# A change to a kernel

A Trainium2 kernel in raw Bass. Each change is traced through the code before it is run; then its result is given, and at the end why.

## The inputs

From the reference program:

~~~python
D_MODEL = 1024
BATCH = 1
SEQ = 512
DEPTH = 2
DEC_BATCH = 8
DEC_SEQ = 8
PAST_LEN = 2048
PAGE_SIZE = 128
N_MIXERS = 2
N_MLSTM = (DEPTH + 1) // 2
N_SWA = DEPTH // 2
MLSTM_HEADS = 4
MLSTM_DV = D_MODEL // MLSTM_HEADS
MLSTM_DK = MLSTM_DV // 2
MLSTM_CHUNK = 64
SWA_HEAD_DIM = 64
SWA_HEADS = D_MODEL // SWA_HEAD_DIM
SWA_KV_HEADS = 4
SWA_GROUP = SWA_HEADS // SWA_KV_HEADS
WINDOW = 128
ROT_DIM = SWA_HEAD_DIM // 4
ROPE_THETA = 500000.0
D_FF = 2816
CONV_W = 3
EPS = 1e-6
kernel_name = 'hybrid_mlstm_swa_convglu_step'
_drawn_inputs = setup_inputs
def setup_inputs(seed: int = 0) -> dict:
    key = jax.random.key(seed)
    ks = jax.random.split(key, 24)
    f32 = jnp.float32
    nrm = lambda k, shape, s: jax.random.normal(k, shape, f32) * s
    w_buf = min(WINDOW, PAST_LEN)
    mlstm_in_width = 2 * MLSTM_HEADS * MLSTM_DK + 2 * MLSTM_HEADS * MLSTM_DV + 2 * MLSTM_HEADS
    swa_in_width = (SWA_HEADS + 2 * SWA_KV_HEADS) * SWA_HEAD_DIM
    b_gates = jnp.concatenate([
        nrm(ks[0], (N_MLSTM, MLSTM_HEADS), 0.1),
        3.0 + nrm(ks[1], (N_MLSTM, MLSTM_HEADS), 0.1)], axis=-1)
    return {
        'x_prompt': nrm(ks[2], (BATCH, SEQ, D_MODEL), 1.0),
        'x_sample': nrm(ks[3], (DEC_BATCH, DEC_SEQ, D_MODEL), 1.0),
        'state_mlstm_C': nrm(ks[4], (N_MLSTM, DEC_BATCH, MLSTM_HEADS, MLSTM_DK, MLSTM_DV), 0.1),
        'state_mlstm_n': nrm(ks[5], (N_MLSTM, DEC_BATCH, MLSTM_HEADS, MLSTM_DK), 0.5),
        'state_mlstm_m': nrm(ks[6], (N_MLSTM, DEC_BATCH, MLSTM_HEADS), 1.0),
        'cache_swa_k': nrm(ks[7], (N_SWA, DEC_BATCH, w_buf, SWA_KV_HEADS, SWA_HEAD_DIM), 1.0),
        'cache_swa_v': nrm(ks[8], (N_SWA, DEC_BATCH, w_buf, SWA_KV_HEADS, SWA_HEAD_DIM), 1.0),
        'state_ffn_conv': nrm(ks[9], (DEPTH, DEC_BATCH, CONV_W - 1, D_FF), 1.0),
        'norm_mix': 1.0 + nrm(ks[10], (DEPTH, D_MODEL), 0.02),
        'norm_ffn': 1.0 + nrm(ks[11], (DEPTH, D_MODEL), 0.02),
        'w_mlstm_in': nrm(ks[12], (N_MLSTM, D_MODEL, mlstm_in_width), D_MODEL ** -0.5),
        'b_mlstm_gates': b_gates,
        'mlstm_head_norm': 1.0 + nrm(ks[13], (N_MLSTM, MLSTM_HEADS * MLSTM_DV), 0.02),
        'w_mlstm_out': nrm(ks[14], (N_MLSTM, MLSTM_HEADS * MLSTM_DV, D_MODEL), (MLSTM_HEADS * MLSTM_DV) ** -0.5),
        'w_swa_qkv': nrm(ks[15], (N_SWA, D_MODEL, swa_in_width), D_MODEL ** -0.5),
        'swa_q_norm': 1.0 + nrm(ks[16], (N_SWA, SWA_HEAD_DIM), 0.02),
        'swa_k_norm': 1.0 + nrm(ks[17], (N_SWA, SWA_HEAD_DIM), 0.02),
        'swa_sinks': nrm(ks[18], (N_SWA, SWA_HEADS), 0.5),
        'w_swa_out': nrm(ks[19], (N_SWA, SWA_HEADS * SWA_HEAD_DIM, D_MODEL), (SWA_HEADS * SWA_HEAD_DIM) ** -0.5),
        'w_ffn_up': nrm(ks[20], (DEPTH, D_MODEL, 2 * D_FF), D_MODEL ** -0.5),
        'ffn_conv_w': nrm(ks[21], (DEPTH, CONV_W, D_FF), CONV_W ** -0.5),
        'ffn_conv_b': nrm(ks[22], (DEPTH, D_FF), 0.02),
        'w_ffn_down': nrm(ks[23], (DEPTH, D_FF, D_MODEL), D_FF ** -0.5),
    }
def setup_inputs(seed=0):
    import zlib
    import numpy as np
    out = dict(_drawn_inputs(seed))
    spreads = {}
    factors = {'mlstm_head_norm': 4.544,
     'swa_q_norm': 8.0,
     'swa_k_norm': 2.834,
     'swa_sinks': 64.0,
     'ffn_conv_b': 4.068}
    for name, (base, spread) in spreads.items():
        noise = np.random.default_rng([zlib.crc32(name.encode()), seed]).standard_normal(out[name].shape)
        drawn = base * np.exp(spread * noise) if base else spread * noise
        out[name] = __import__('jax').numpy.asarray(drawn.astype(out[name].dtype))
    for name, factor in factors.items():
        out[name] = (out[name] * factor).astype(out[name].dtype)
    return out
~~~

## The kernel

This version passes the check below. Parts that the changes do not touch are left out, as marked.

~~~python
import concourse.bass as bass
from concourse import mybir
from contextlib import ExitStack
D = 1024
SEQ = 512
NB, TB = 8, 8
NS = NB * TB
T = SEQ + NS
HALF = T // 2
KD = D // 128
FF = 2816
KF = FF // 128
TT = 5
ROWS = [128, 128, 128, 128, NS]
MH, DK, DV = 4, 128, 256
# ... lines 16 to 58 left out
CONST = [("ident", 128), ("ones", 128), ("eps", 1), ("sel", 4 * 128), ("cmask", 128), ("bmask", NS), ("blk", NB),
# ... lines 60 to 70 left out
NFIRST = COFF["sel"][0]
def build(nc, I, O):
# ... lines 73 to 75 left out
    with ctx:
# ... lines 77 to 101 left out
        three = sb("three", [128, TT * DV + T])
        sqsum, rstd = three[:, 0:T], three[:, TT * DV:]
# ... lines 104 to 119 left out
        vM = sb("vM", [128, TT, MH, DV + 1], into=ph)
        so = sb("so", [128, 4, T], into=ph)
        C0 = sb("C0", [128, 2, NB, DV], into=ph)
# ... lines 123 to 126 left out
        sel16 = sb("sel16", [68, 4 * 128], bf16, into=ph)
# ... lines 128 to 148 left out
        Cst = sb("Cst", [128, 2, 4, DV + 1], into=ph)
        w4 = sb("w4", [128, 2, SEQ], into=ph)
        ws64 = sb("ws64", [NS, MH, NS], into=ph)
        wsP = sb("wsP", [NS, MH, 128], into=ph)
        qr = sb("qr", [128, 2, SEQ - 128], into=ph)
# ... lines 154 to 162 left out
        ftok = three[:, 0:TT * DV].rearrange("p (a b) -> p a b", a=TT)
        stat = sb("stat", [128, 4, TT], into=ph)
# ... lines 165 to 170 left out
        both = ExitStack()
# ... lines 172 to 219 left out
        val1 = C[:, COFF["sel"][0]:COFF["sel"][0] + T]
# ... lines 221 to 228 left out
        PS = ctx.enter_context(nc.psum_tensor("PS", [128, 8, 512], f32))
# ... lines 230 to 256 left out
        hsem = {s: sem("head_" + s) for s in ("r", "d", "s", "ss", "es", "ws", "nraw", "nq", "q", "e", "w", "kwm", "u", "c", "num", "cs", "csi",
# ... lines 258 to 282 left out
        def split_act(act, n, freed=None, inc=1):
            num, slot, turn = n
# ... lines 285 to 287 left out
            elif not (isinstance(num, int) and num < RING):
                act.wait_ge(unit_used, num - (RING - 1))
            nc.scalar.activation(wH[:, slot, :], stage[:, slot, :], ACT.Copy, scale=WSCALE).then_inc(hi_ready, inc)
        def split_dve(dve, n, inc=1):
            num, slot, turn = n
            dve.wait_ge(hi_ready, num + inc)
# ... lines 294 to 323 left out
        def down_bank(g, bank=None):
            p, j = divmod(g, BLOCKS)
            return PS[:, 4 * (p % 2) + (BANK[j] if bank is None else bank), 0:HALF]
        def block_high(act, L, g):
# ... lines 328 to 342 left out
            nc.scalar.activation(blk[:, g % RING, 0, :], WEIGHT[j], ACT.Copy, scale=WSCALE).then_inc(hi_ready, 1)
        def block_low(dve, L, g):
            num = block_num(L, g)
            dve.wait_ge(hi_ready, num + 1)
# ... lines 347 to 368 left out
        def n2_high(act, L, i):
# ... lines 370 to 373 left out
            nc.scalar.activation(sH[:, 0:WQ], stage[:, 1, 0:WQ], ACT.Copy, scale=WSCALE).then_inc(hi_ready, 1)
# ... lines 375 to 378 left out
        def s34_high(act, L, i):
# ... lines 380 to 383 left out
            nc.scalar.activation(sH[:, WQ:3 * WQ], stage[:, 1, :], ACT.Copy, scale=WSCALE).then_inc(hi_ready, 2)
# ... lines 385 to 433 left out
        def keep_block(act, L, g):
# ... lines 435 to 444 left out
            nc.scalar.activation(val[row][:, a:a + HALF], down_bank(g), ACT.Copy).then_inc(ff["copied"], 1)
# ... lines 446 to 484 left out
        def fm_unit(pe, n, ks, xs, out, first, last, k_wait=None, done=True, at=0):
            num, slot, _ = n
            pe.wait_ge(lo_ready, num + 1)
# ... lines 488 to 529 left out
        def act_tile(act, name, i, row, m, buf):
            act.wait_ge(res[name][0], m + 1 + SX[name])
            nc.scalar.activation(zH[:, m, :], xT[:, m, :], ACT.Copy, scale=pd[:, m, row:row + 1]).then_inc(nrm["hi"], 1)
            act.wait_ge(res[name][1], m + 1)
            nc.scalar.activation(ntmp[:, buf, :], xT[:, m, :], ACT.Square).then_inc(nrm["tmp"], 1)
# ... lines 535 to 541 left out
        def pair_scaled(act, L, k):
# ... lines 543 to 546 left out
            for q in range(2):
                m = nc.scalar.activation(zz[:, 2 * q:2 * q + 2, :], halves(xT[:, k + KQ * q, :]), ACT.Copy,
# ... lines 549 to 561 left out
        def t_high(act, L, k):
            act.wait_ge(turned_x["sum"], 4 * L + k + 1)
            nc.scalar.activation(newTH[:, :, k, :], tt4[:, :, :], ACT.Copy).then_inc(turned_x["high"], 1)
# ... lines 565 to 730 left out
        def act_stripe(act, r, a=0, b=4, n=0):
            m, _ = done_order(r)
            act.wait_ge(ytr, r + 1 + n)
            nc.scalar.activation(ytok[:, a:b, 128 * m:128 * (m + 1)],
                                 PS[:, stripe_banks(r, n)[0], 128 * a:128 * b].rearrange("p (a t) -> p a t", t=128),
                                 ACT.Copy).then_inc(yA, 1)
# ... lines 737 to 741 left out
        def act_ffn(act, L):
# ... lines 743 to 756 left out
            def hidden_raw(i):
                act.wait_ge(ff["h32"], KF * L + 2 * i + 2)
                nc.scalar.activation(hidH[:, i, 0:3, :], h4[:, 1:4, :], ACT.Copy).then_inc(mix["raw"], 1)
            def hidden_turned(i):
                act.wait_ge(mix["sum"], KH * L + i + 1)
                nc.scalar.activation(hidH[:, i, 3:7, :], tmix, ACT.Copy).then_inc(mix["high"], 1)
            def keep(i, which):
# ... lines 764 to 767 left out
                nc.scalar.activation(val[row][:, a:a + HALF], up_psum(0), ACT.Copy).then_inc(ff["copied"], 1)
# ... lines 769 to 829 left out
            def norm_tile(r):
                m, adds = done_order(r)
                act.wait_ge(added, adds)
                nc.scalar.activation(zH[:, m, :], xT[:, m, :], ACT.Copy, scale=pd[:, m, 1:2]).then_inc(nrm["hi"], 1)
                act.wait_ge(down_sq, r + 1)
                nc.scalar.activation(ntmp[:, r % 2, :], xT[:, m, :], ACT.Square).then_inc(nrm["tmp"], 1)
            for g in range(PAIRS * BLOCKS):
                p, j = divmod(g, BLOCKS)
                keep_block(act, L, g)
                if L and g == 0:
                    act.wait_ge(ctr, 1)
                    for lay in range(2):
                        nc.scalar.activation(crow[:, lay, :], PS[0:CONV_ROWS, 4 + lay, :], ACT.Copy).then_inc(cin, 1)
# ... lines 843 to 1121 left out
        def group_evac(act, g):
# ... lines 1123 to 1125 left out
            if kind == "cache":
                J, b = divmod(4 * args, NB)
                m = nc.scalar.activation(KcT[:, J, b:b + 4, :], ps, ACT.Copy)
            elif kind == "q":
                c, tt = args
                if tt < 4:
                    m = nc.scalar.activation(qTT[:, c, :, 128 * tt:128 * (tt + 1)], ps, ACT.Copy, scale=qwT[:, 0:1])
                else:
                    m = nc.scalar.activation(qS[:, c, :, :].rearrange("p b (g t) -> p g b t", t=TB),
                                             ps[:, :, 0:NS].rearrange("p g (b t) -> p g b t", t=TB), ACT.Copy,
                                             scale=qwT[:, 0:1])
            else:
                m = nc.scalar.activation(kTT[:, :, 128 * args:128 * args + ROWS[args]], ps[:, 0:2, 0:ROWS[args]],
                                         ACT.Copy)
            m.then_inc(asem["trA"], 1)
        def st_of(x):
            return x % 4 if ITEMS[x][0] >= 0 else 4 + ITEMS[x][1]
        LATE_SPLIT = NI - 1
        DEFERRED = 0
        def late(x):
            return ITEMS[x][0] < 0 or x < DEFERRED
        def lates(x):
            return sum(late(y) for y in range(x))
        def last_late(x):
            return max((y for y in range(x) if late(y)), default=None)
        def qkv_part(c, tt, part):
            src, cols = tm_parts(tt)[part]
            c0 = 512 * QKV[c]
            if c == 0:
                return src, qtok[0:ROWS[tt], tt, c0 + cols.start:c0 + cols.stop], cols
            dst = qtok[0:ROWS[tt], tt, c0:c0 + 512].rearrange("p (g a d) -> p a g d", a=2, d=HD)
            if tt < TT - 1:
                return src.rearrange("p (a g d) -> p a g d", a=2, d=HD), dst, cols
            return src.rearrange("p (g d) -> p g d", d=HD), dst[:, part], cols
        def score_banks(x):
            return 2 * (x % 2)
        def out_of(x):
            n, J, hp = ITEMS[x]
            if n >= 0:
                return (PS[:, 7 if late(x) else 6, 0:256].rearrange("p (a q) -> p a q", a=2),
                        (lambda h: h[:, 4 * J + hp:4 * J + hp + 3:2, 128 * n:128 * (n + 1)]))
            return (PS[:, 7, 0:256].rearrange("p (i k t) -> p i k t", i=4, t=TB),
# ... lines 1168 to 1173 stand in the diff
        def x_tile(a, tt):
            return a[:, :, 128 * tt:128 * tt + ROWS[tt]]
        def x_turned(tt):
            return PS[:, 2 * (tt % 4):2 * (tt % 4) + 2, :].rearrange("p a (k t) -> p (a k) t", t=128)[:, :, 0:ROWS[tt]]
        @block.tensor
        def _(pe):
            pe.wait_ge(dI, 16)
            pe.wait_ge(dD, 16 * 3)
            for k in range(KD):
                m = nc.tensor.transpose(PS[:, 6, 5 * k:5 * (k + 1)], rowsD[:, 128 * k:128 * (k + 1)], ident[0:5, 0:5])
            m.then_inc(pd_tr, 1)
            def keep_busy(tt, bank, n):
                for k in range(n):
                    nc.tensor.transpose(PS[:, bank, 128 * (k % 4):128 * (k % 4 + 1)],
                                        xtok[:, tt, 128 * k:128 * (k + 1)], ident)
            for tt in range(TT):
                if tt == 2:
                    keep_busy(0, 4, 5)
                if tt == 3:
                    pe.wait_ge(pd_in, 1)
                    keep_busy(0, 6, 8)
                if tt == 4:
                    pe.wait_ge(xA, 1)
                    keep_busy(0, 0, 6)
                pe.wait_ge(dX[tt], 16)
                r = ROWS[tt]
                for k in range(KD):
                    m = nc.tensor.transpose(PS[:, 2 * (tt % 4) + k // 4, 128 * (k % 4):128 * (k % 4) + r],
                                            xtok[0:r, tt, 128 * k:128 * (k + 1)], ident[0:r, 0:r])
                m.then_inc(x_tr, 1)
            def first_unit():
                pe.wait_ge(xA, 2)
                pe.wait_ge(lo_ready, 1)
                for hf in range(2):
# ... lines 1208 to 1281 left out
            for c in range(2):
                if c:
                    gate_columns()
                for u in range(4):
                    if c:
                        keys_turn(u)
                    num, slot, _ = unit("v", c, u)
                    pe.wait_ge(lo_ready, num + 1)
# ... lines 1290 to 1292 left out
                        rows = ROWS[tt]
                        for kk in range(2):
                            for a, b in THREE:
                                m = tm_product(tt, (hnH, hnL)[b][:, 2 * u + kk, 128 * tt:128 * tt + rows],
                                               (wH, wL)[a][:, slot, 512 * kk:512 * (kk + 1)],
                                               u == 0 and kk == 0 and (a, b) == THREE[0],
                                               u == 3 and kk == 1 and (a, b) == THREE[2])
                        if tt == TT - 1:
                            m.then_inc(unit_used, 1)
                        elif u == 3:
                            m.then_inc(tile_done["v"], 1)
            keys_turn(4)
            def gate_tile(t):
                if t == 0:
                    pe.wait_ge(gsem["kw"], 4)
                elif t % 2:
                    pe.wait_ge(free["o"], t)
                else:
                    pe.wait_ge(hsem["csi"], t)
                fm_unit(pe, unit("o", t // 4, t % 4), range(KD), normed, pair(3), True, True)
            def sample_weights():
                pe.wait_ge(free["v"], TT + 10)
                pe.wait_ge(gsem["kts"], 1)
                for h in range(MH):
                    nc.tensor.matmul(PS[0:NS, 3, NS * h:NS * (h + 1)], sel16[:, 128 * h:128 * h + NS],
                                     R16[:, SEQ:T], start=(h == 0), stop=False, skip_group_check=True)
                for h in range(MH):
                    nc.tensor.matmul(PS[0:NS, 3, NS * h:NS * (h + 1)], ident16[0:NS, 0:NS], bm16[:, :],
                                     start=False, stop=(h == MH - 1), skip_group_check=True)
                for h in range(MH):
                    m = nc.tensor.matmul(PS[0:NS, 3, 256 + NS * h:256 + NS * (h + 1)], kT[:, h, SEQ:T],
                                         qT[:, h, SEQ:T], start=False, stop=True, skip_group_check=True)
                m.then_inc(hsem["ss"], 1)
                for h in range(MH):
# ... lines 1327 to 1344 stand in the diff
                                 stop=True).then_inc(hsem["d"], 1)
                for i in range(4):
                    m = nc.tensor.matmul(PS[:, 2, 128 * i:128 * (i + 1)], kT[:, h, 128 * i:128 * (i + 1)],
                                         qT[:, h, 128 * i:128 * (i + 1)], start=True, stop=True)
                m.then_inc(hsem["s"], 1)
            def head_states(h, chunks):
                for i in chunks:
                    if i >= 2:
                        pe.wait_ge(hsem["c"], 4 * h + i - 1)
                    elif h:
                        pe.wait_ge(hsem["f"], h)
                    else:
                        pe.wait_ge(hsem["nraw"], 2)
                    nc.tensor.matmul(PS[:, 4 + i % 2, 0:DV + 1], kw[:, i, 128 * h:128 * (h + 1)], vM[:, i, h, :],
                                     start=True, stop=True).then_inc(hsem["u"], 1)
            def head_old_memories(h):
                hb = h % 2
                pe.wait_ge(hsem["q"], h + 1)
                if h == 0:
                    pe.wait_ge(hsem["ws"], 1)
                pe.wait_ge(dC0[hb], 16 * (h // 2 + 1))
                nc.tensor.matmul(PS[:, 3, 0:DV + 1], wsP[:, h, :], vM[0:NS, 4, h, :], start=True, stop=False,
                                 skip_group_check=True)
                nc.tensor.matmul(PS[:, 3, DV:DV + 1], nqP[:, hb, :], ones[:, 0:1], start=False, stop=False,
                                 skip_group_check=True)
                for s in range(2):
                    for g in range(4):
                        nc.tensor.matmul(PS[32 * g:32 * (g + 1), 3, 0:DV], qsP[:, hb, s, 32 * g:32 * (g + 1)],
                                         C0[:, hb, 4 * s + g, :], start=False, stop=(s == 1), skip_group_check=True)
            def head_values(h):
# ... lines 1375 to 1380 stand in the diff
                    nc.tensor.matmul(out, w, vM[:, i, h, 0:DV], start=True, stop=(i == 0), skip_group_check=True)
                    if i:
                        q = qr[:, hb, 128 * (i - 1):128 * i]
                        nc.tensor.matmul(out, q, Cst[:, hb, i - 1, 0:DV], start=False, stop=True,
                                         skip_group_check=True)
                    m = nc.tensor.matmul(nq, w, ones[:, 0:1], start=True, stop=(i == 0), skip_group_check=True)
                    if i:
                        m = nc.tensor.matmul(nq, q, Cst[:, hb, i - 1, DV:DV + 1], start=False, stop=True,
                                             skip_group_check=True)
                m.then_inc(hsem["num"], 1)
            def head_samples(h, rnd):
                if rnd == 0:
                    pe.wait_ge(free["o"], 2 * h + 2)
                    pe.wait_ge(hsem["kwm"], h + 1)
                else:
                    pe.wait_ge(hsem["csi"], 2 * h + 1)
                for i in range(2):
                    for g in range(2):
                        b = 4 * g + 2 * rnd + i
                        m = nc.tensor.matmul(PS[:, 6 + g, 256 * i:256 * (i + 1)], kwm[32 * g:32 * (g + 1), b, :],
                                             vM[32 * g:32 * (g + 1), 4, h, 0:DV], start=True, stop=True)
                m.then_inc(hsem["cs"], 1)
# ... lines 1403 to 1409 stand in the diff
                    for tt in range(4):
                        nc.tensor.transpose(PS[:, long[e], 128 * tt:128 * (tt + 1)],
# ... lines 1412 to 1428 stand in the diff
                head_samples(h, 0)
                head_values(h)
                head_samples(h, 1)
            def mout_part(u, ks, k_wait=None):
                fm_unit(pe, unit("mout", 0, u), ks, gated, pair(MOUT_PAIR[u]), ks[0] == 0, ks[-1] == KD - 1,
                        k_wait=k_wait, done=(ks[-1] == KD - 1), at=ks[0])
            def gated_ready(k):
                pe.wait_ge(hsem["lo"], k + 1)
            pe.wait_ge(res["mout"][0], 2)
            mout_part(0, range(6), gated_ready)
            pe.wait_ge(hsem["csi"], 2 * MH)
            mout_part(1, range(4))
            pe.wait_ge(hsem["f"], MH)
            nc.tensor.transpose(PS[0:36, 3, 2 * DK:3 * DK], nnew[:, :], ident)
            head_turn(MH - 1)
            def mout_half(hf, ks):
                num, slot, _ = unit("mout", 0, 2)
                pe.wait_ge(lo_ready, num + 1)
                for k in ks:
                    for a, b in THREE:
                        m = nc.tensor.matmul(pair(MOUT_PAIR[2])[:, hf, :], (wH, wL)[a][:, slot, 128 * k:128 * (k + 1)],
                                             gated(b, k)[:, HALF * hf:HALF * (hf + 1)],
                                             start=(k == 0 and (a, b) == THREE[0]),
                                             stop=(k == KD - 1 and (a, b) == THREE[2]))
                return m
            mout_part(1, range(4, 6))
            mout_half(0, range(6))
            mout_part(0, range(6, KD), gated_ready)
            mout_part(1, range(6, KD))
            pe.wait_ge(res["mout"][0], 4)
            mout_half(0, range(6, KD))
            pe.wait_ge(hsem["g"], 2 * MH)
            pe.wait_ge(hsem["nin"], 1)
            mout_half(1, range(KD)).then_inc(unit_used, 1)
# ... lines 1463 to 1505 left out
            for c in range(3):
                for u in range(4):
# ... lines 1508 to 1510 left out
                    num, slot, _ = unit("qkv", c, u)
                    pe.wait_ge(lo_ready, num + 1)
# ... lines 1513 to 1690 left out
        def _(act):
# ... lines 1692 to 1695 left out
            def x_high(tt):
                act.wait_ge(nrm["tmp"], tt + 1)
                nc.scalar.activation(x_tile(hnH, tt), x_tile(z32, tt), ACT.Copy).then_inc(nrm["hi"], 1)
            def x_copy(tt):
                nc.scalar.activation(x_tile(xT, tt), x_turned(tt), ACT.Copy).then_inc(xA, 1)
# ... lines 1701 to 1711 left out
            for tt in range(TT):
                x = xtok[0:ROWS[tt], tt, :]
                m = nc.scalar.activation(x, x, ACT.Square, accum_out=xss[0:ROWS[tt], tt:tt + 1])
# ... lines 1715 to 1719 left out
            nc.scalar.activation(gwH[:, :, :], gwS[:, :, :], ACT.Copy, scale=WSCALE).then_inc(gsem["w_hi"], 1)
# ... lines 1721 to 1723 left out
            nc.scalar.activation(halves(rstd[:, :]), pair(3), ACT.Copy).then_inc(nrm["rs"], 1)
# ... lines 1725 to 1736 left out
            nc.scalar.activation(R[:, T:T + RW], R[:, T:T + RW], ACT.Exp).then_inc(gsem["exps"], 1)
            nc.scalar.activation(E1[:, 0:SEQ], GB[:, 0:SEQ], ACT.Exp, scale=-2.0)
            nc.scalar.activation(E1[:, SEQ:].rearrange("p (g s t) -> p s g t", s=4, t=TB)[:, 0:2],
                                 GB[:, SEQ:T].rearrange("p (s g t) -> p s g t", s=2, t=TB), ACT.Exp, scale=-2.0)
            nc.scalar.activation(WS[:, :], WS[:, :], ACT.Exp).then_inc(gsem["rows"], 1)
            for u in range(4):
                split_act(act, ahead(unit("v", 0, u)))
            act.wait_ge(gsem["cols"], 1)
            for j in range(4):
                act.wait_ge(gsem["kt"], j + 1)
                for h in range(MH):
                    m = nc.scalar.activation(kw[:, j, 128 * h:128 * (h + 1)], PS[:, 6 + j % 2, 128 * h:128 * (h + 1)],
                                             ACT.Copy, scale=gcol[:, j, 4 + h:5 + h])
                m.then_inc(gsem["kw"], 1)
                split_act(act, ahead(unit("v", 1, j)))
            act.wait_ge(gsem["kt"], TT)
            nc.scalar.activation(kts[:, :], PS[0:NS, 6, :], ACT.Copy).then_inc(gsem["kts"], 1)
            def gate_sigmoid(t):
                act.wait_ge(hsem["sat"], t + 1)
                o = so[:, t % 4, :]
                link("A", act, nc.scalar.activation(o, o, ACT.Exp))
                link("A", act, nc.scalar.activation(o, o, ACT.Ln, bias=ones[:, 0:1]))
                nc.scalar.activation(o, o, ACT.Exp, scale=-1.0).then_inc(hsem["so"], 1)
                split_act(act, ahead(unit("o", t // 4, t % 4)))
            def head_exps(h):
                hb = h % 2
                act.wait_ge(hsem["d"], h + 1)
                if h >= 2:
                    act.wait_ge(hsem["num"], h - 1)
                for i in range(4):
                    m = nc.scalar.activation(w4[:, hb, 128 * i:128 * (i + 1)], PS[:, 0, 128 * i:128 * (i + 1)],
                                             ACT.Exp, bias=gcol[:, i, h:h + 1])
                m.then_inc(hsem["e"], 1)
            def head_high(h):
# ... lines 1771 to 1782 stand in the diff
                                                 bias=gcol[0:NS, 4, g:g + 1])
                    m.then_inc(hsem["es"], 1)
# ... lines 1785 to 1805 stand in the diff
            nc.scalar.activation(nrow[:, :], PS[0:36, 3, 2 * DK:3 * DK], ACT.Copy).then_inc(hsem["nin"], 1)
            act_fm_res(act, "mout", 1, 2, 0)
            act_rstd(act, 1)
            t_high(act, 0, KQ - 1)
            act_ffn(act, 0)
            def column_rstd():
                act.wait_ge(nrm["ps"], 3)
                tall, short = rcol[:, 0:4], rcol[0:NS, 4:5]
                nc.scalar.activation(tall, PS[:, 5, 0:4], ACT.Ln, bias=eps, scale=1.0 / D)
                link("A", act, nc.scalar.activation(short, PS[0:NS, 5, 4:5], ACT.Ln, bias=eps[0:NS, :], scale=1.0 / D))
                nc.scalar.activation(tall, tall, ACT.Exp, scale=-0.5)
                link("A", act, nc.scalar.activation(short, short, ACT.Exp, scale=-0.5))
                nc.scalar.activation(tall, tall, ACT.Copy, scale=1.0 / WSCALE)
                nc.scalar.activation(short, short, ACT.Copy, scale=1.0 / WSCALE).then_inc(nrm["rs"], 1)
                act.wait_ge(nrm["rs"], 3)
            act.preload_act_table_set("natural_log_exp_and_others")
            def rms(c):
                act.wait_ge(asem["rss"], c + 1)
                r = rss[:, :, 0:8 if c else 4]
                link("A", act, nc.scalar.activation(r, r, ACT.Ln, bias=eps, scale=1.0 / HD))
                m = nc.scalar.activation(r, r, ACT.Exp, scale=-0.5)
                if c == 2:
                    link("A", act, m)
                    r = rss[:, 0:TT - 1, :]
                    m = nc.scalar.activation(r, r, ACT.Copy, scale=HD ** -0.5)
                m.then_inc(asem["rs"], 1)
            act.wait_ge(asem["cz"], 2)
            for c in range(3):
                for u in range(3):
                    if c == 2:
                        for g in BEFORE_UNIT[u]:
                            group_evac(act, g)
                    if c and u == 0:
                        rms(c - 1)
                    split_act(act, ahead(unit("qkv", c, u)))
# ... lines 1841 to 1848 left out
                for tt in range(TT):
                    tm_done(act, "qkv", c, tt)
                    r = ROWS[tt]
                    for part in range(len(tm_parts(tt))):
                        src, dst, cols = qkv_part(c, tt, part)
                        wide = min(normed_cols, cols.stop) - cols.start
                        if wide > 0:
                            m = nc.scalar.activation(sqx(tt)[0:r, cols.start:cols.start + wide], tm_parts(tt)[part][0][:, 0:wide],
                                                     ACT.Square, scale=rcol[0:r, tt:tt + 1])
                        if c < 2:
                            m = nc.scalar.activation(dst, src, ACT.Copy, scale=rcol[0:r, tt:tt + 1])
# ... lines 1860 to 1880 left out
            def out_high(x):
# ... lines 1882 to 1886 left out
                nc.scalar.activation(cols(hnH), src, ACT.Copy).then_inc(asem["oh"], 1)
# ... lines 1888 to 1893 left out
            for x in range(NI):
# ... lines 1895 to 1906 left out
                if n == 0:
                    nc.scalar.activation(PT[:, x % 2, 1, :], PS[:, 5, :], ACT.Copy).then_inc(asem["pt"], 1)
                else:
                    nc.scalar.activation(PT[:, x % 2, :, :], PS[:, 4:6, :], ACT.Copy).then_inc(asem["pt"], 1)
# ... lines 1911 to 1920 left out
        def _(dve):
# ... lines 1922 to 2016 left out
            nc.vector.memset(vM[:, :, :, DV:DV + 1], 1.0)
            nc.vector.memset(R16[:, :], 0.0)
            link("V", dve, nc.vector.memset(sel16[:, :], 0.0))
            dve.wait_ge(dC, 16)
            for part in range(3):
                nc.vector.tensor_copy(sel16[32 * part:32 * part + 4, :], const("sel", 4))
# ... lines 2023 to 2030 left out
            for c in range(2):
# ... lines 2032 to 2049 left out
                for tt in range(TT):
                    tm_done(dve, "v", c, tt)
                    dst = vM[0:ROWS[tt], tt, 2 * c:2 * c + 2, 0:DV]
# ... lines 2053 to 2065 left out
            def head_queries(h):
                hb = h % 2
                n0h = n0T[:, :].rearrange("p (s g h) -> p s g h", s=2, h=MH)[:, :, :, h:h + 1]
                dve.wait_ge(hsem["r"], h + 1)
                if h >= 2:
                    dve.wait_ge(hsem["num"], h - 1)
                own = qsP[:, hb, :, :].rearrange("p s (g r t) -> p s g r t", r=4, t=TB)
# ... lines 2073 to 2076 left out
                nc.vector.tensor_copy(dec[:, hb, 0:3],
                                      PS[:, 1, 0:SEQ - 128].rearrange("p (i t) -> p i t", t=128)[:, :, 127])
                nc.vector.tensor_copy(dec[:, hb, 3:3 + NB], samples(PS[:, 1, RW - NS:RW])[:, :, TB - 1])
                for s in range(2):
                    nc.vector.tensor_tensor(spread(nqP[:, hb, :])[:, s], own[:, s, :, s, :],
                                            n0h[:, s].to_broadcast([128, 4, TB]), ALU.mult)
                nc.vector.tensor_tensor(qr[:, hb, :], qT[:, h, 128:SEQ], PS[:, 1, 0:SEQ - 128],
                                        ALU.mult).then_inc(hsem["q"], 1)
            def head_weights(h):
                hb = h % 2
                dve.wait_ge(hsem["e"], h + 1)
                dve.wait_ge(hsem["s"], h + 1)
                nc.vector.tensor_tensor(w4[:, hb, :], w4[:, hb, :], PS[:, 2, :], ALU.mult).then_inc(hsem["w"], 1)
# ... lines 2090 to 2092 left out
            def sample_weights():
                dve.wait_ge(hsem["es"], 1)
                for h in range(MH):
                    m = nc.vector.tensor_tensor(spread(wsP[:, h, :]), by_group(ws64[:, h, :]),
                                                by_group(PS[0:NS, 3, 256 + NS * h:256 + NS * (h + 1)]), ALU.mult)
                m.then_inc(hsem["ws"], 1)
            def head_keys(h):
                if h:
                    dve.wait_ge(hsem["cs"], 2 * h)
                nc.vector.tensor_tensor(kwm[:, :, :], kts[:, 128 * h:128 * (h + 1)].unsqueeze(1).to_broadcast([NS, NB, DK]),
                                        wsm[:, h, :].unsqueeze(2).to_broadcast([NS, NB, DK]), ALU.mult) \
                    .then_inc(hsem["kwm"], 1)
            def head_states(h, chunks):
                hb = h % 2
                dve.wait_ge(hsem["q"], h + 1)
                if h >= 2:
                    dve.wait_ge(c_out[hb], 32 * (h // 2))
                for i in chunks:
                    dve.wait_ge(hsem["u"], 4 * h + i + 1)
                    if i == 0:
                        nc.vector.tensor_copy(Cst[:, hb, 0, :], PS[:, 4, 0:DV + 1]).then_inc(hsem["c"], 1)
                        continue
                    dve.wait_ge(hsem["c"], 4 * h + i)
                    nc.vector.scalar_tensor_tensor(out=Cst[:, hb, i, :], in0=Cst[:, hb, i - 1, :],
                                                   scalar=dec[:, hb, i - 1:i], in1=PS[:, 4 + i % 2, 0:DV + 1],
                                                   op0=ALU.mult, op1=ALU.add).then_inc(hsem["c"], 1)
            def gate_input(t):
                dve.wait_ge(unit_used, SEG0["o"] + t + 1)
                o = so[:, t % 4, :]
                nc.vector.scalar_tensor_tensor(out=halves(o), in0=pair(3), scalar=-1.0 / WSCALE,
                                               in1=halves(rstd[:, :]), op0=ALU.mult, op1=ALU.mult).then_inc(free["o"], 1)
                dve.wait_ge(free["o"], t + 1)
                nc.vector.tensor_scalar(o, o, 88.0, None, ALU.min).then_inc(hsem["sat"], 1)
            def head_normaliser(h):
# ... lines 2127 to 2133 stand in the diff
                link("V", dve, nc.vector.scalar_tensor_tensor(out=stat[:, 1, :], in0=e1c[:, :, h], scalar=EPS,
                                                              in1=stat[:, 1, :], op0=ALU.mult, op1=ALU.max))
            def head_stats(h):
                dve.wait_ge(hsem["sq"], h + 1)
                nc.vector.scalar_tensor_tensor(out=stat[:, 2, :], in0=stat[:, 0, :], scalar=1.0 / DV,
                                               in1=stat[:, 1, :], op0=ALU.mult, op1=ALU.add).then_inc(hsem["z"], 1)
            def head_new_memories(h, rnd):
                hb = h % 2
                dve.wait_ge(hsem["cs"], 2 * h + rnd + 1)
                if rnd == 0:
                    n0h = n0T[:, :].rearrange("p (b h) -> p b h", h=MH)[:, :, h]
                    nc.vector.tensor_copy(nnew[:, h:h + 1], Cst[:, hb, 3, DV:DV + 1])
                    link("V", dve, nc.vector.tensor_tensor(nmul[:, :], n0h, dec[:, hb, 3:3 + NB], ALU.mult))
                    nc.vector.tensor_tensor(nnew[:, 4:36].rearrange("p (b h) -> p b h", h=MH)[:, :, h], nmul[:, :],
                                            nraw[:, NB * h:NB * (h + 1)], ALU.add)
                for i in range(2):
                    for g in range(2):
                        b = 4 * g + 2 * rnd + i
                        m = nc.vector.scalar_tensor_tensor(
                            out=C0[:, hb, b, :], in0=C0[:, hb, b, :], scalar=dec[:, hb, 3 + b:4 + b],
                            in1=PS[:, 6 + g, 256 * i:256 * (i + 1)], op0=ALU.mult, op1=ALU.add)
                m.then_inc(hsem["csi"], 1)
            def head_gate(h):
                dve.wait_ge(hsem["t"], h + 1)
                dve.wait_ge(hsem["so"], 2 * h + 2)
                if h:
                    dve.wait_ge(hsem["lo"], 2 * h)
                long, short = turn_banks(h)
                for e in range(2):
                    nw, o = pd[:, 2 * h + e, 4:5], so[:, (2 * h + e) % 4, :]
                    nc.vector.scalar_tensor_tensor(out=hs[:, e, 0:SEQ], in0=PS[:, long[e], :], scalar=nw, in1=o[:, 0:SEQ],
                                                   op0=ALU.mult, op1=ALU.mult)
                    for s in range(2):
                        m = nc.vector.scalar_tensor_tensor(
                            out=by_group(hs[:, e, SEQ:T])[:, s], in0=spread(PS[:, short, 128 * e:128 * (e + 1)])[:, s],
                            scalar=nw, in1=by_group(o[:, SEQ:T])[:, s], op0=ALU.mult, op1=ALU.mult)
                    m.then_inc(hsem["g"], 1)
            def head_low(h):
                for e in range(2):
                    dve.wait_ge(hsem["hi"], 2 * h + e + 1)
                    nc.vector.tensor_tensor(gated(1, 2 * h + e), hs[:, e, :], gated(0, 2 * h + e),
                                            ALU.subtract).then_inc(hsem["lo"], 1)
            dve.wait_ge(gsem["kts"], 1)
            dve.wait_ge(hsem["pad"], 1)
            for h in range(MH):
# ... lines 2179 to 2186 stand in the diff
                head_states(h, range(4) if h else (0, 1))
                if h:
                    head_gate(h - 1)
                split_dve(dve, ahead(unit("o", h // 2, 2 * (h % 2))))
# ... lines 2191 to 2196 stand in the diff
                head_new_memories(h, 0)
                split_dve(dve, ahead(unit("o", h // 2, 2 * (h % 2) + 1)))
                head_normaliser(h)
                head_new_memories(h, 1)
                head_stats(h)
            head_gate(MH - 1)
            head_low(MH - 1)
            dve.wait_ge(hsem["lo"], 2 * MH)
            dve_fm_res(dve, "mout", 1, 2, 0, MOUT_PAIR)
            dve_ffn(dve, 0)
            def norm_rope(c):
                nh = 8 if c else 4
                c0 = 512 * QKV[c]
                x = qtok[:, :, c0:c0 + 64 * nh]
                x4 = x.rearrange("p t (h d) -> p t h d", d=HD)
                nc_ = nc.vector
                dve.wait_ge(free["qkv"], TT * (c + 2))
                out = rss[:, :, 0:nh]
                if c:
                    out = out.rearrange("p t (g a) -> p t a g", a=2)
                for tt in range(TT):
                    s = sqx(tt)[0:ROWS[tt], 0:64 * nh]
                    if c:
                        s = s.rearrange("p (a g d) -> p a g d", a=2, d=HD)
                    else:
                        s = s.rearrange("p (h d) -> p h d", d=HD)
                    m = nc_.tensor_reduce(out[0:ROWS[tt], tt], s, AX.X, ALU.add)
                m.then_inc(asem["rss"], 1)
                yield
                dve.wait_ge(asem["rs"], c + 1)
                link("V", dve, nc_.tensor_tensor(x4, x4, rss[:, :, 0:nh].unsqueeze(3).to_broadcast([128, TT, nh, HD]),
                                                 ALU.mult))
                yield
                if c == 0:
# ... lines 2231 to 2367 left out
        def _(sp):
            def load(n, src, cols=1024):
                num, slot, _turn = n
                if not (isinstance(num, int) and num < RING):
                    sp.wait_ge(lo_ready, num - (RING - 1))
# ... lines 2373 to 2440 left out
            fm("o", win, 2 * MH * DK + MH * DV)
# ... lines 2442 to 2466 left out
        def _(pool):
# ... lines 2468 to 2479 left out
            g0 = 2 * MH * DK + 2 * MH * DV
# ... lines 2481 to 2499 left out
            for h in range(MH):
                pool.wait_ge(hsem["csi"], 2 * h + 2)
                store(O["sample_C"][0, :, h].rearrange("b d e -> d b e"), C0[:, h % 2, :, :], c_out[h % 2])
                store(O["prompt_C"][0, 0, h], Cst[:, h % 2, 3, 0:DV], c_out[h % 2])
# ... lines 2504 to 2552 left out
def constants():
# ... lines 2554 to 2561 left out
    put("sel", np.kron(np.eye(4), np.ones((1, 128))), 4)
# ... lines 2563 to 2568 left out
    for tt in range(4):
# ... lines 2570 to 2594 left out
_OUTS = [("y_prompt", (1, SEQ, D)), ("y_sample", (NB, TB, D)),
         ("prompt_C", (1, 1, MH, DK, DV)), ("prompt_n", (1, 1, MH, DK)), ("prompt_m", (1, 1, MH)),
         ("prompt_k", (1, 1, WIN, KVH, HD)), ("prompt_v", (1, 1, WIN, KVH, HD)), ("prompt_conv", (2, 1, 2, FF)),
         ("sample_C", (1, NB, MH, DK, DV)), ("sample_n", (1, NB, MH, DK)), ("sample_m", (1, NB, MH)),
# ... lines 2599 to 2607 left out
    I = {n: nc.dram_tensor("in_" + n, a.shape, f32, kind="ExternalInput").ap() for n, a in arrays.items()}
# ... lines 2609 to 2612 left out
~~~

## The check

Each version is built for the chip and then run in the instruction-level simulator with its race detector on. The run must end, and the outputs must be finite and agree with the reference within bounds. A version can fail by a data race, a semaphore race, a deadlock, NaN or inf, wrong values, a read of memory that it has not written, or a refusal by the build. The simulator fills memory that was never written with NaN and refuses most reads of bytes that still belong to an earlier tile. The race detector takes semaphore waits and drains, with what follows from them, as order. Queue order serves between TensorE's matmuls and transposes, except in the row-tile case below; on another engine it does not order a compute instruction's write after an earlier compute instruction's read, whatever the distance. It also counts as data races, when nothing orders them, two engines on one PSUM bank and 32-partition quadrant, reads included; two matmuls from different row tiles of one tiling mode into one bank and quadrant; and two Pool instructions in which different Q7 cores both read or both write the same 16 partitions, the cores being counted from each operand's start partition. A wait on an engine's compute instruction covers its earlier compute instructions. Most reads of SBUF or PSUM bytes last written under another tensor's name are refused, padding included.

## Change 1, to the kernel above

~~~diff
--- before.py
+++ after.py
@@ -1168,6 +1168,7 @@
                     (lambda h: h[:, :, SEQ + 32 * J:SEQ + 32 * (J + 1)].rearrange("p k (i t) -> p i k t", t=TB)))
         def turn_banks(h):
             return ((0, 2), 1) if h < MH - 1 else ((4, 5), 3)
+        NUM_BANK = (4, 5, 0, 2)
         MOUT_PAIR = (0, 3, 1, 2)
         QK_PAIR = (1, 0, 2, 1, 0, 2, 1, 3)
         diag = ntmp[:, :, :].rearrange("p a b -> p (a b)")
@@ -1327,18 +1328,21 @@
                     m = nc.tensor.matmul(PS[:, 4, NB * h:NB * (h + 1)], kts[:, 128 * h:128 * (h + 1)], wsm[:, h, :],
                                          start=(h == 0), stop=True, skip_group_check=True)
                 m.then_inc(hsem["nraw"], 1)
-            def head_scores(h):
+            def head_rows(h):
                 if h == 0:
                     pe.wait_ge(free["v"], TT + 8)
                     pe.wait_ge(gsem["parts"], 1)
                     pe.wait_ge(hsem["pad"], 1)
                 else:
-                    pe.wait_ge(hsem["w"], h)
                     pe.wait_ge(hsem["q"], h)
                 if h >= 2:
                     pe.wait_ge(hsem["g"], 2 * (h - 1))
                 sel = sel16[:, 128 * h:128 * (h + 1)]
                 nc.tensor.matmul(PS[:, 1, 0:RW], sel, R16[:, T:T + RW], start=True, stop=True).then_inc(hsem["r"], 1)
+            def head_scores(h):
+                if h:
+                    pe.wait_ge(hsem["g"], 2 * h)
+                sel = sel16[:, 128 * h:128 * (h + 1)]
                 nc.tensor.matmul(PS[:, 0, :], sel, R16[:, 0:SEQ], start=True, stop=False)
                 nc.tensor.matmul(PS[:, 0, :].rearrange("p (i t) -> p i t", i=4), ident16[:, :],
                                  cm16[:, :].unsqueeze(1).to_broadcast([128, 4, 128]), start=False,
@@ -1375,6 +1379,16 @@
                 hb = h % 2
                 pe.wait_ge(hsem["w"], h + 1)
                 pe.wait_ge(hsem["c"], 4 * h + 4)
+                if h < MH - 1:
+                    for i in range(4):
+                        out = PS[:, NUM_BANK[i], 0:DV + 1]
+                        m = nc.tensor.matmul(out, w4[:, hb, 128 * i:128 * (i + 1)], vM[:, i, h, :], start=True,
+                                             stop=(i == 0))
+                        if i:
+                            m = nc.tensor.matmul(out, qr[:, hb, 128 * (i - 1):128 * i], Cst[:, hb, i - 1, :],
+                                                 start=False, stop=True)
+                    m.then_inc(hsem["num"], 1)
+                    return
                 for i in range(4):
                     out, nq = PS[:, 4 + i // 2, DV * (i % 2):DV * (i % 2 + 1)], PS[:, 3, DV + 1 + i:DV + 2 + i]
                     w = w4[:, hb, 128 * i:128 * (i + 1)]
@@ -1403,7 +1417,6 @@
             def head_turn(h):
                 pe.wait_ge(hsem["f"], h + 1)
                 if h + 1 < MH:
-                    pe.wait_ge(hsem["w"], h + 2)
                     pe.wait_ge(hsem["q"], h + 2)
                 long, short = turn_banks(h)
                 for e in range(2):
@@ -1412,17 +1425,20 @@
                                             ftok[:, tt, 128 * e:128 * (e + 1)], ident)
                     m = nc.tensor.transpose(PS[:, short, 128 * e:128 * (e + 1)], ftok[:, 4, 128 * e:128 * (e + 1)], ident)
                 m.then_inc(hsem["t"], 1)
+            head_rows(0)
             head_scores(0)
             sample_weights()
             for h in range(MH):
                 if h:
-                    head_scores(h)
+                    head_rows(h)
                 gate_tile(2 * h)
                 head_states(h, (0, 1))
                 if h:
                     head_turn(h - 1)
                     head_states(h, (2, 3))
                 gate_tile(2 * h + 1)
+                if h:
+                    head_scores(h)
                 head_old_memories(h)
                 if h == 0:
                     head_states(h, (2, 3))
@@ -1771,12 +1787,16 @@
                 for e in range(2):
                     act.wait_ge(hsem["g"], 2 * h + e + 1)
                     nc.scalar.activation(gated(0, 2 * h + e), hs[:, e, :], ACT.Copy).then_inc(hsem["hi"], 1)
-            def num_of(tt):
-                return PS[:, 3, 0:DV] if tt == 4 else PS[:, 4 + tt // 2, DV * (tt % 2):DV * (tt % 2 + 1)]
+            def num_of(h, tt):
+                if tt == 4:
+                    return PS[:, 3, 0:DV]
+                if h < MH - 1:
+                    return PS[:, NUM_BANK[tt], 0:DV]
+                return PS[:, 4 + tt // 2, DV * (tt % 2):DV * (tt % 2 + 1)]
             act.wait_ge(gsem["m_out"], 32)
             for h in range(MH):
-                head_exps(h)
                 if h == 0:
+                    head_exps(h)
                     act.wait_ge(hsem["ss"], 1)
                     for g in range(MH):
                         m = nc.scalar.activation(ws64[:, g, :], PS[0:NS, 3, NS * g:NS * (g + 1)], ACT.Exp,
@@ -1785,21 +1805,22 @@
                 gate_sigmoid(2 * h)
                 if h:
                     head_high(h - 1)
+                    head_exps(h)
                 gate_sigmoid(2 * h + 1)
                 act.wait_ge(hsem["num"], h + 1)
                 if h:
                     act.wait_ge(hsem["z"], h)
                 for tt in range(TT):
-                    if tt == TT - 1:
+                    if tt == (TT - 1 if h == MH - 1 else 0):
                         act.wait_ge(hsem["nq"], h + 1)
-                    m = nc.scalar.activation(ftok[:, tt, :], num_of(tt), ACT.Square,
+                    m = nc.scalar.activation(ftok[:, tt, :], num_of(h, tt), ACT.Square,
                                              accum_out=stat[:, 0, (tt + 1) % TT:(tt + 1) % TT + 1])
                 m.then_inc(hsem["sq"], 1)
                 act.wait_ge(hsem["z"], h + 1)
                 link("A", act, nc.scalar.activation(stat[:, 2, :], stat[:, 2, :], ACT.Ln))
                 link("A", act, nc.scalar.activation(stat[:, 3, :], stat[:, 2, :], ACT.Exp, scale=-0.5))
                 for tt in range(TT):
-                    m = nc.scalar.activation(ftok[:, tt, :], num_of(tt), ACT.Copy,
+                    m = nc.scalar.activation(ftok[:, tt, :], num_of(h, tt), ACT.Copy,
                                              scale=stat[:, 3, (tt + 1) % TT:(tt + 1) % TT + 1])
                 m.then_inc(hsem["f"], 1)
             head_high(MH - 1)
@@ -2127,7 +2148,12 @@
                 dve.wait_ge(hsem["num"], h + 1)
                 if h:
                     dve.wait_ge(hsem["f"], h)
-                nc.vector.tensor_copy(stat[:, 1, :], PS[:, 3, DV:DV + TT]).then_inc(hsem["nq"], 1)
+                if h < MH - 1:
+                    nc.vector.tensor_copy(stat[:, 1, 0:3], PS[:, 3:6, DV])
+                    nc.vector.tensor_copy(stat[:, 1, 3:4], PS[:, NUM_BANK[2], DV:DV + 1])
+                    nc.vector.tensor_copy(stat[:, 1, 4:5], PS[:, NUM_BANK[3], DV:DV + 1]).then_inc(hsem["nq"], 1)
+                else:
+                    nc.vector.tensor_copy(stat[:, 1, :], PS[:, 3, DV:DV + TT]).then_inc(hsem["nq"], 1)
                 dve.wait_ge(hsem["nq"], h + 1)
                 link("V", dve, nc.vector.scalar_tensor_tensor(out=stat[:, 1, :], in0=stat[:, 1, :], scalar=EPS,
                                                               in1=stat[:, 1, :], op0=ALU.mult, op1=ALU.mult))
@@ -2179,8 +2205,7 @@
                 head_queries(h)
                 if h == 0:
                     sample_vectors()
-                head_weights(h)
-                if h == 0:
+                    head_weights(h)
                     sample_weights()
                 head_keys(h)
                 gate_input(2 * h)
@@ -2191,6 +2216,8 @@
                 if h:
                     head_low(h - 1)
                 gate_input(2 * h + 1)
+                if h:
+                    head_weights(h)
                 if h == 0:
                     head_states(h, (2, 3))
                     dve.wait_ge(hsem["c"], 4)
~~~

### Trace

1. Hunks.
 - `NUM_BANK = (4, 5, 0, 2)` is added: one PSUM bank per prompt chunk.
 - `head_scores` splits. `head_rows` writes bank 1 and increments `r`. `head_scores` writes banks 0 and 2, increments `d` and `s`, and gains `g >= 2h` in place of `w >= h`.
 - `head_values` for h<3 gets four 257-column groups in banks 4, 5, 0, 2.
 - `head_turn` loses `w >= h+2`.
 - The PE loop runs `head_rows` first; `head_scores` runs after `gate_tile(2h+1)`.
 - ACT: `num_of(h, tt)`; `head_exps(h)` for h>0 moves behind `head_high(h-1)`; the `nq` wait moves to tt=0 for h<3.
 - DVE normaliser: three copies from five banks. DVE loop: `head_weights(h)` for h>0 moves behind `gate_input(2h+1)`.

2. Bank 1. `head_rows(0)` keeps the old waits for h=0 (`free["v"]`, `parts`, `pad`).
 - For h=1 it waits `q >= 1`, whose increment is on the last bank 1 read of `head_queries(0)`. The hidden `sample_vectors()` on DVE might read bank 1 after that. It stands before `head_weights(0)`, and PE has already passed `pe.wait_ge(hsem["w"], h + 1)` in `head_values(0)`, so it is covered.
 - For h=2, bank 1 last held head 0's turned samples, read by `head_gate(0)`; `g >= 2` covers it. For h=3, `g >= 4`.
 - Then `head_turn(h-1)` overwrites bank 1 under `q >= h+1`, meaning `head_queries(h)` is done. Closed.

3. Banks 0 and 2, head 1. Does anything still use them when `head_turn(0)` writes?
 - Head 0's numerators for chunks 2 and 3 are there. ACT reads them in Square and Copy, with `f` on the last Copy. `head_turn(0)` waits `f >= 1`.
 - DVE reads column 256 before `nq`. ACT waits `nq >= 1` before its first Square, so `f` carries DVE's reads too.
 - The removed `w >= 2` protected scores that are no longer there at this time, since `head_scores(1)` comes later.
 - `head_scores(1)` overwrites the turned data under `g >= 2`, both increments of `head_gate(0)`. The second increment also covers the `e=1` reads of bank 2. Head 3 waits `g >= 6`. Closed.

4. `head_values(h)`, h<3, writing 4, 5, 0, 2.
 - Banks 4 and 5 last held state products; `c >= 4h+4` means DVE has read chunks 0 to 3.
 - Bank 0 was read by `head_exps(h)`: `head_weights` waits `e >= h+1`, then increments `w`, and PE waits `w >= h+1`. Bank 2 was read by `head_weights` itself, under the same `w`.
 - Each bank holds one group: i=0 has `start=True, stop=True`; i=1..3 start, then add with `start=False, stop=True`. The page "PSUM" says `first_mm` clears only its own bank, so no group cuts another. 257 fp32 columns fit the 512 of a bank.
 - The operands `vM[:, i, h, :]` and `Cst[:, hb, i-1, :]` include column 256. For `vM` it is `memset(vM[:, :, :, DV:DV + 1], 1.0)`; `head_states` already multiplies the full 257 columns. `Cst` is copied and updated over all 257. The result in column 256 equals the former `w·ones + q·Cst[DV]`. Closed.

5. Bank 3. `head_old_memories(h)` starts over cols 0:257. Its previous readers, ACT's tt=4 and DVE's column DV, are finished by `f >= h`, waited in `head_turn(h-1)`. For h=0 `ws >= 1` stands as before. The group is unaffected by the numerators, now in other banks.

6. Normaliser order. ACT writes stat index `(tt + 1) % TT`: tt=4 at 0, 0 at 1, 1 at 2, 2 at 3, 3 at 4. The copies give index 0..2 from banks 3, 4, 5 (samples, chunks 0, 1), index 3 from `NUM_BANK[2]`=0 and index 4 from `NUM_BANK[3]`=2. These agree. Shapes: [128,3] from `PS[:, 3:6, DV]`, then [128,1] twice. VectorE may read PSUM, one tensor input each. Only the third increments `nq`; a wait on it covers the earlier two, and DVE itself waits `nq` before using them. The old `stat[:, 1, :]` is free by `f >= h`.

7. Does DVE collide with another engine during those copies? ACT's first Square on these banks waits `nq` at tt=0 when h<3. PE after `num` goes to `head_samples(h, 1)` in banks 6 and 7, then bank 1, the gate pair, then `head_states(h+1)` under `f >= h+1`. Nothing touches 0, 2, 3, 4, 5 early. For h=3, ACT starts on banks 4 and 5 while DVE reads only bank 3, and tt=4 waits. Closed.

8. Deadlock, middle trip h=1.
 - PE: rows (`q>=1`), gate tile 2 (`csi>=2`), states 0,1 (`f>=1`), turn 0 (`f>=1`, `q>=2`), states 2,3 (`c>=5,6`), gate tile 3 (`free o>=3`), scores (`g>=2`), old memories, samples, values (`w>=2`, `c>=8`).
 - DVE: queries (`r>=2`, from rows), keys, gate_input(2), states 0..3 (`u` up to 8, PE reaches them without `g`), gate 0 (`t>=1`, `so>=2`), split, low 0 (`hi`), gate_input(3) (unit of tile 3, issued before scores), weights (`e>=2`, `s>=2`), new memories (`cs>=3`).
 - ACT: sigmoid 2 (`sat>=3`), high 0 (`g`), exps 1 (`d>=2`), sigmoid 3 (`sat>=4`).
 - Chain: gate 0 gives `g=2`; scores give `d`, `s`; exps give `e`; weights give `w`; values follow. Exps waits for scores, and scores wait for nothing later on ACT: `so >= 2` came in trip 0. The DVE split behind new memories needs sigmoid 3's `split_act`, which follows exps, and DVE has passed weights by then. No cycle.

9. Weight units: does gate tile 3 need a split that now runs later? `ahead` and `RING` are left out. The split of `ahead(unit("o", 0, 3))` needs sigmoid 3, after tile 3 is used, so tile 3's own split comes from an earlier unit on every reading of `ahead`. Sigmoid 3 is later than before, but its DVE partner was already behind new memories. Closed.

10. SBUF hazards. `head_exps(h)` writes `w4[hb]`, for h>=2 after `num >= h-1`; PE's reads of that buffer are done. `ftok` is rewritten after `num >= h+1`, which follows `head_turn(h-1)` on PE. `qr` and `dec` keep their waits. In `head_scores`, `sel` is redefined locally, so no missing name.

11. Tail, h=3. `turn_banks(3)` is (4,5),3, and the numerators use the old layout. `mout` uses pairs from 0 onward: bank 1's turned head 2 is read by `g >= 6`, waited in `head_scores(3)`; banks 0 and 2 are free by `w >= 4`, waited in `head_values(3)`. Half 1 waits `g >= 8` and `nin`. These waits survive the change.

12. Weighing. No fault remains. The riskiest new access is the numerators of heads 0 to 2 in banks 0 and 2, between the scores and the turned tiles. `pe.wait_ge(hsem["w"], h + 1)` closes it before, and `pe.wait_ge(hsem["f"], h + 1)`, with `nq` ahead of it, closes it after. `g >= 2h` closes the next scores. The remaining doubt lies in left-out helpers such as `ahead`. The forecast is a pass.

Verdict before the run: it passes the check (chance of passing: 88 in 100).

### Result

The version passed the check. It also gave the right result on a Trainium2 chip.

## Why change 1 passed

A near version failed with a data race:

~~~text
PsumBankConflict: PSUM bank conflict (core 0): Activation READ(PS) and the earlier DVE READ(PS) both use PSUM bank 4, partitions 0-31, and nothing orders them: the earlier instruction is DVE instruction #135 and engine Activation is only synchronized with DVE instructions through #126.
Prior Instruction I-9276 : DVE TensorCopy wait:S[head_num]>=1 out=[dt.float32@stat_set+5:[[20, 128], [1, 3]]] in=[dt.float32@PS_set+1792:[[4096, 128], [512, 3]]] 
[cut]
~~~

From that version to this one:

~~~diff
--- before.py
+++ after.py
@@ -1812,5 +1812,5 @@
                     act.wait_ge(hsem["z"], h)
                 for tt in range(TT):
-                    if tt == TT - 1:
+                    if tt == (TT - 1 if h == MH - 1 else 0):
                         act.wait_ge(hsem["nq"], h + 1)
                     m = nc.scalar.activation(ftok[:, tt, :], num_of(h, tt), ACT.Square,
~~~

The easiest place to break is two engines reading one PSUM bank. The change puts one chunk of heads 0 to 2 in each bank of `NUM_BANK = (4, 5, 0, 2)`, with its normaliser in column 256 beside the values. DVE's `nc.vector.tensor_copy(stat[:, 1, 0:3], PS[:, 3:6, DV])` and ACT's first Square, on bank 4, are both released by `num`.

In the near version ACT waited for `nq` only at `tt == TT - 1`, so its Squares on banks 4, 5, 0 and 2 had no order with the DVE copies; its later Copies wait for `z`, which follows them. The message names bank 4 and a DVE copy starting at `PS_set+1792` (3 × 512 + 256), three banks 512 apart, under `head_num>=1`: the first copy, for head 0. The ACT instruction is cut off; likely the Square at tt = 0.

The passing line waits at tt = 0 for h < 3. The `nq` increment sits on the last of three copies, and a wait on it covers the engine's earlier compute instructions. Before the change the normaliser's DVE copy read only bank 3, which ACT read only at tt = 4, so the late wait was enough; head 3 keeps that layout.

The rule is in the check's text, the message and the Trainium skill's PSUM page, which counts reads against reads as collisions. The near version on a chip: not run.

The trace in hindsight. The forecast was right. Step 7 decided it: "ACT's first Square on these banks waits `nq` at tt=0 when h<3", and for h = 3 DVE reads only bank 3. The first of these is the pair the near version fails on. Step 6 supplies the other half, that a wait for the third copy covers the first two; its stat indices recount correctly (samples 0, chunks 1 to 4). Step 9 rested on the left-out `ahead` and `RING`, so "on every reading" was a guess; the pass settles that the build and simulator met no deadlock there.

To carry over. When a change moves one engine's PSUM read into banks that another engine also reads, check that the wait between them stands before the second engine's first access to any of those banks, since reads against reads collide too.
